# A change to a kernel

A Trainium2 kernel in Tile. Each change is traced through the code before it is run; then its result is given, and at the end why.

## The inputs

From the reference program:

~~~python
D_MODEL = 1024
BATCH = 1
SEQ = 2048
DEPTH = 1
GRID_W = 64
NA_W = D_MODEL // 2
NA_HEAD_DIM = 64
NA_HEADS = NA_W // NA_HEAD_DIM
NA_KH = 8
NA_KW = 16
ML_W = D_MODEL // 2
ML_HEADS = 4
ML_HEAD_DIM = ML_W // ML_HEADS
MIX_W = NA_W + ML_W
ML_CHUNK = 64
CONV_W = 5
EPS = 1e-6
IN_SPLITS = (NA_W,) * 4 + (ML_W,) * 5 + (ML_HEADS,) * 4
IN_W = 4 * NA_W + 5 * ML_W + 4 * ML_HEADS
kernel_name = 'hybrid_natten2d_bimlstm_block'
_drawn_inputs = setup_inputs
def setup_inputs(seed: int = 0) -> dict:
    key = jax.random.key(seed)
    ks = jax.random.split(key, 14)
    D = D_MODEL
    x = jax.random.normal(ks[0], (BATCH, SEQ, D), jnp.float32)
    c = jax.random.normal(ks[1], (BATCH, D), jnp.float32)
    w_ada = jax.random.normal(ks[2], (DEPTH, D, 3 * D), jnp.float32) * (0.5 * D ** -0.5)
    b_ada = jax.random.normal(ks[3], (DEPTH, 3 * D), jnp.float32) * 0.02
    norm_w = 1.0 + 0.1 * jax.random.normal(ks[4], (DEPTH, D), jnp.float32)
    w_in = jax.random.normal(ks[5], (DEPTH, D, IN_W), jnp.float32) * (D ** -0.5)
    n_main = 4 * NA_W + 5 * ML_W
    fgate_base = jnp.linspace(3.0, 6.0, ML_HEADS, dtype=jnp.float32)
    gk = jax.random.split(ks[6], 5)
    b_in = jnp.concatenate([
        0.02 * jax.random.normal(gk[0], (DEPTH, n_main), jnp.float32),
        0.1 * jax.random.normal(gk[1], (DEPTH, ML_HEADS), jnp.float32),
        fgate_base + 0.1 * jax.random.normal(gk[2], (DEPTH, ML_HEADS), jnp.float32),
        0.1 * jax.random.normal(gk[3], (DEPTH, ML_HEADS), jnp.float32),
        fgate_base + 0.1 * jax.random.normal(gk[4], (DEPTH, ML_HEADS), jnp.float32),
    ], axis=-1)
    conv_w = jax.random.normal(ks[7], (DEPTH, CONV_W, 2 * ML_W), jnp.float32) * (CONV_W ** -0.5)
    conv_b = 0.02 * jax.random.normal(ks[8], (DEPTH, 2 * ML_W), jnp.float32)
    rpb = 0.1 * jax.random.normal(ks[9], (DEPTH, NA_HEADS, 2 * NA_KH - 1, 2 * NA_KW - 1), jnp.float32)
    ml_norm_w = 1.0 + 0.1 * jax.random.normal(ks[10], (DEPTH, ML_W), jnp.float32)
    w_out = jax.random.normal(ks[11], (DEPTH, MIX_W, D), jnp.float32) * (MIX_W ** -0.5)
    final_norm_w = 1.0 + 0.1 * jax.random.normal(ks[12], (D,), jnp.float32)
    return {'x': x, 'c': c, 'w_ada': w_ada, 'b_ada': b_ada, 'norm_w': norm_w, 'w_in': w_in,
            'b_in': b_in, 'conv_w': conv_w, 'conv_b': conv_b, 'rpb': rpb, 'ml_norm_w': ml_norm_w,
            'w_out': w_out, 'final_norm_w': final_norm_w}
def setup_inputs(seed=0):
    import zlib
    import numpy as np
    out = dict(_drawn_inputs(seed))
    spreads = {}
    factors = {'b_ada': 3.871, 'norm_w': 2.874, 'conv_b': 49.926, 'rpb': 8.0, 'ml_norm_w': 3.844}
    for name, (base, spread) in spreads.items():
        noise = np.random.default_rng([zlib.crc32(name.encode()), seed]).standard_normal(out[name].shape)
        drawn = base * np.exp(spread * noise) if base else spread * noise
        out[name] = __import__('jax').numpy.asarray(drawn.astype(out[name].dtype))
    for name, factor in factors.items():
        out[name] = (out[name] * factor).astype(out[name].dtype)
    return out
~~~

## The kernel

This version passes the check below. Parts that the changes do not touch are left out, as marked.

~~~python
import itertools
from contextlib import ExitStack
import concourse.bass as bass
import concourse.tile as tile
from concourse import mybir
from concourse.masks import make_identity
F32 = mybir.dt.float32
F32R = mybir.dt.float32r
AF = mybir.ActivationFunctionType
ALU = mybir.AluOpType
PSUM = bass.MemoryType.PSUM
DRAM = bass.MemoryType.DRAM
P = 128
D = 1024
T = 2048
KT = D // P
NG = 4
GT = 512
# ... lines 19 to 47 left out
class Kernel:
# ... lines 49 to 73 left out
    def scratch(self):
# ... lines 75 to 83 left out
        self.d_wo = d.tile([KT, P, D], F32, name="d_wo")
# ... lines 85 to 91 left out
    def constants(self):
# ... lines 93 to 103 left out
        self.gT = c.tile([P, KT], F32, name="gT")
        self.shT = c.tile([P, KT], F32, name="shT")
# ... lines 106 to 113 left out
    def phase1(self):
# ... lines 115 to 119 left out
        self.hhi, self.hlo = [], []
# ... lines 121 to 130 left out
        for nm, pl in (("a", wa), ("b", wb)):
            self.wslot.append(tuple(pl.tile([P, KT, 272 if nm == "a" else 256], F32R, name=f"w{part}_{nm}") for part in ("hi", "lo")))
# ... lines 133 to 139 left out
        self.pp = self.pool(ps1a, "pp", bufs=4, space=PSUM)
        self.tp = self.pool(ps1a, "tp", bufs=3, space=PSUM)
        self.sp = self.pool(ps1a, "sp", bufs=1, space=PSUM)
# ... lines 143 to 156 left out
    def token_tiles(self, g):
        for part, held in (("hi", self.hhi), ("lo", self.hlo)):
            held.append(self.hpools[g].tile([P, KT, GT], F32R, tag=f"h{part}{g}", name=f"h{part}{g}"))
    def stage_tile(self, name):
        self.stages.reverse()
        return self.stages[1].tile([P, 1032], F32, tag="st", name=name).rearrange("p (o c) -> p o c", o=4)
    def load_w(self, blk, slot, halves=(0, 1)):
        for part in self.raw_w(blk, slot, halves):
            part()
    def raw_w(self, blk, slot, halves=(0, 1)):
        nc = self.nc
        hi, lo = self.wslot[slot]
        def part(half):
            raw = self.raw.tile([P, 4, 256], F32, tag=f"raw{half}", name=f"raw_{blk}_{half}")
            nc.sync.dma_start(raw, self.w_main[blk, :, 4 * half : 4 * half + 4, :])
            ks = slice(4 * half, 4 * half + 4)
            def run(eng=nc.gpsimd):
                nc.scalar.activation(hi[:, ks, :256], raw, AF.Copy)
                step = eng.tensor_tensor(lo[:, ks, :256], raw, hi[:, ks, :256].bitcast(F32), ALU.subtract)
                if blk > 2 and eng is nc.vector:
                    self.behind(step, self.evicted)
            return run
        return [part(half) for half in halves]
    def start(self, left):
        nc = self.nc
        ada_s = ExitStack()
        ada = self.pool(ada_s, "ada", bufs=1)
        xp = self.xpool
        cact = ada.tile([P, KT], F32, name="cact")
        bias = ada.tile([P, 24], F32, name="bada")
        nw = ada.tile([P, KT], F32, name="nw")
        xt, xs = {}, {}
        def load_x(tt):
            g, j = divmod(tt, 4)
            if g in (1, 2):
                if j == 0:
                    xs[g] = self.hpools[g + 1].tile([P, 4, D], F32, tag=f"hhi{g + 1}", name=f"xs_{g}")
                t = xs[g][:, j, :]
            else:
                t = xp.tile([P, D], F32, tag="x", bufs=4, name=f"x_{tt}")
            nc.sync.dma_start(t, self.x[tt * P : (tt + 1) * P, :])
            xt[tt] = t
        def square(tt, ssq):
            junk = xp.tile([P, D], mybir.dt.bfloat16, tag="junk", bufs=1, name=f"junk_{tt}")
            nc.scalar.activation(junk, xt[tt], AF.Square, accum_out=ssq[:, tt % 4 : tt % 4 + 1])
        def roots(tts, ssq):
            rst = xp.tile([P, 4], F32, tag="rst", bufs=2, name=f"rst_{tts[0]}")
            nc.vector.tensor_scalar(ssq, ssq, 1.0 / D, EPS, ALU.mult, ALU.add)
            self.rsqrt(xp, rst, ssq, f"x{tts[0]}")
            return rst
        def scale_x(tt, rst):
            r = rst[:, tt % 4 : tt % 4 + 1]
            if tt < 4:
                nc.scalar.activation(xt[tt], xt[tt], AF.Copy, scale=r)
            else:
                nc.vector.tensor_scalar(xt[tt], xt[tt], r, None, ALU.mult)
        def ada_load(e, kt):
            w = sums[e, kt] = ada.tile([P, 2, 256], F32, tag="wada", bufs=12, name=f"wada_{e}_{kt}")
            src = self.w_ada[kt * P : (kt + 1) * P, 0 : 2 * D].rearrange("p (a c) -> p a c", a=2)
            nc.sync.dma_start(w, src[:, :, e * 256 : (e + 1) * 256])
        def added(e, left, right):
            for j in range(4):
                left_tile = left[:, j // 2, (j % 2) * P : (j % 2 + 1) * P]
                groups[e] -= 1
                nc.tensor.matmul(mods[e][:, j : j + 1], left_tile, right, start=False, stop=groups[e] == 0)
        def opened(e):
            groups[e] = 4 * (1 + len(direct[e]))
            mods[e] = self.sp.tile([P, 4], F32, tag="sp", name=f"mod_{e}")
            nc.tensor.matmul(mods[e], self.ident, bias[:, 4 * e : 4 * e + 4], start=True, stop=False)
        def summed(e, kt):
            w, c = sums.pop((e, kt)), cact[:, kt : kt + 1]
            if kt in direct[e]:
                added(e, w, c)
            elif kt == 0:
                acc[e] = ada.tile([P, 2, 256], F32, tag="acc", bufs=2, name=f"acc_{e}")
                nc.vector.tensor_scalar(acc[e], w, c, None, ALU.mult)
            else:
                nc.vector.scalar_tensor_tensor(acc[e], w, c, acc[e], ALU.mult, ALU.add)
            next(stream, None)
        def total(e):
            added(e, acc.pop(e), self.ones[:, 0:1])
        def columns(e):
            ks, ps = slice(2 * e, 2 * e + 2), mods.pop(e)
            for j in range(2):
# ... lines 241 to 247 stand in the diff
            if k not in tps:
                tps[k] = self.tp.tile([P, GT], F32, tag="tp", name=f"tp_0_{k}")
            for tt in tts:
                nc.tensor.transpose(tps[k][:, tt * P : (tt + 1) * P], xt[tt][:, k * P : (k + 1) * P], self.ident)
        def first_h(k):
            hi = self.hhi[0][:, k, :]
            tp = tps.pop(k)
            h = xp.tile([P, GT], F32, tag="h", bufs=2, name=f"h_0_{k}")
            for dst in (hi, h):
                nc.scalar.activation(dst, tp, AF.Identity, bias=self.shT[:, k : k + 1], scale=self.gT[:, k : k + 1])
            return lambda: nc.vector.tensor_tensor(self.hlo[0][:, k, :], h, hi.bitcast(F32), ALU.subtract)
        def make_h(tiles, k):
            g, o = divmod(tiles[0], 4)
            n = len(tiles) * P
            tp = self.tp.tile([P, GT], F32, tag="tp", name=f"tp_{tiles[0]}_{k}")[:, :n]
            for j, tt in enumerate(tiles):
                nc.tensor.transpose(tp[:, j * P : (j + 1) * P], xt[tt][:, k * P : (k + 1) * P], self.ident)
            hi, lo = (part[g][:, k, o * P : o * P + n] for part in (self.hhi, self.hlo))
            nc.scalar.activation(hi, tp, AF.Identity, bias=self.shT[:, k : k + 1], scale=self.gT[:, k : k + 1])
            h = xp.tile([P, GT], F32, tag="h", bufs=2, name=f"h_{tiles[0]}_{k}")[:, :n]
            nc.vector.tensor_scalar(h, tp, self.gT[:, k : k + 1], self.shT[:, k : k + 1], ALU.mult, ALU.add)
            nc.gpsimd.tensor_tensor(lo, h, hi.bitcast(F32), ALU.subtract)
        four = [0, 1, 2, 3]
        raws = []
        def loads():
            for e in range(4):
                for kt in range(KT):
                    ada_load(e, kt)
                    yield
                if e == 1:
                    raws.extend(self.raw_w(0, 0, (1,)))
        stream = loads()
        nc.gpsimd.memset(self.big, BIG)
        nc.scalar.dma_start(cact, self.cT)
        for tt in four:
            load_x(tt)
        nc.scalar.activation(cact, cact, AF.Silu)
        nc.scalar.dma_start(bias, self.b_ada)
        nc.scalar.dma_start(nw, self.norm_w)
        raws.extend(self.raw_w(0, 0, (0,)))
        rg = xp.tile([P, KT, 16], F32, name="rg")
        nc.sync.dma_start(rg, self.w_gate)
        for _ in range(12):
            next(stream)
        hi, lo = self.wslot[0]
        ssq = xp.tile([P, 4], F32, tag="ssq", bufs=2, name="ssq")
        for tt in four:
            square(tt, ssq)
        rst = roots(four, ssq)
        dense = self.pp.tile([P, GT], F32, tag="pp", name="dense")
        for n in range(24):
            nc.tensor.matmul(dense[:, :240], self.ident, self.big, start=True, stop=True)
        opened(0)
        for kt in (0, 2):
            summed(0, kt)
# ... lines 303 to 309 stand in the diff
        for tt in four:
            scale_x(tt, rst)
        for kt in (4, 5, 6, 7):
            summed(0, kt)
        for tt in four:
            for k in range(2):
                turned(k, (tt,))
            if tt < 2:
                summed(0, 2 * tt + 1)
            filler(4)
        total(0)
        columns(0)
        turned(2)
        filler(6)
        first = self.vo_first(0)
        for e in range(4):
            k = 2 * e
            rest = [kt for kt in range(KT) if e < 3 and kt not in direct[e + 1]]
            early = [first_h(k), first_h(k + 1)]
            for n, kt in enumerate(rest):
                summed(e + 1, kt)
                if n in ((2, 4), (2, 4), (4, 6))[e]:
                    early.pop(0)()
                if e == 1 and n == 4:
                    raws[1](nc.vector)
            for fn in early:
                fn()
            if e == 2:
                for _ in stream:
                    pass
                parts = self.raw_w(1, 1)
                nc.sync.dma_start(self.bgate, self.b_row[0:1, 1536:1552].broadcast_to([P, 16]))
                self.load_bias(0)
                self.load_bias(1)
                parts[0](nc.vector)
            def finish():
# ... lines 346 to 358 stand in the diff
        for tt in range(4, 8):
            load_x(tt)
        parts[1]()
        ada_s.close()
        self.hpools[3] = self.pool(left, "ht3", bufs=1)
        for tt in range(8, 12):
            load_x(tt)
        self.small_loads()
        for tt in range(12, 16):
            load_x(tt)
        def next_h(tiles):
            yield
            yield
            for k in (0, 2):
                make_h(tiles, k)
                make_h(tiles, k + 1)
                yield
        def next_w():
            for part in self.raw_w(2, 0):
                yield
                part()
        fills = self.table_fills()
        self.chain = iter(())
        for g in range(NG):
            now = [4 * g + j for j in range(4)]
            tiles = [tt + 4 for tt in now] if g < NG - 1 else []
            ssq = xp.tile([P, 4], F32, tag="ssq", bufs=2, name=f"ssq_{g}") if tiles else None
            if g:
                for k, _ in enumerate(self.vo_first(g)):
                    if k < 3:
                        make_h(now, k + 5)
                    if k == 2:
                        self.flush()
                        next(fills, None)
                    if k >= 4 and tiles:
                        square(tiles[k - 4], ssq)
            else:
                for tt in tiles:
                    square(tt, ssq)
            self.vo_group(0, 0, g, True)
            if tiles:
                rst = roots(tiles, ssq)
                for tt in tiles:
                    scale_x(tt, rst)
            if tiles:
                if g:
                    self.token_tiles(g + 1)
                self.chain = next_h(tiles)
            else:
                self.load_bias(2)
                self.chain = next_w()
            self.vo_group(1, 1, g)
            for _ in self.chain:
                pass
            if tiles:
                make_h(tiles, 4)
            if g == 1:
                self.scale_bias()
            for _ in range(2 if g < NG - 1 else 0):
                next(fills, None)
        for _ in fills:
            pass
        self.flush()
    def gate_row(self, pool):
        nc = self.nc
        cact = pool.tile([P, KT], F32, name="cact2")
        nc.sync.dma_start(cact, self.cT)
        nc.scalar.activation(cact, cact, AF.Silu)
        acc = [self.dec_tile(pool, f"gsum_{j}") for j in range(2)]
        nc.sync.dma_start(self.d_fnw, self.fnw)
        parts = {}
        def load(kt):
            parts[kt] = [self.dec_tile(pool, f"ga_{kt}_{j}") for j in range(2)]
            for j, t in enumerate(parts[kt]):
                nc.sync.dma_start(t, self.w_ada[kt * P : (kt + 1) * P, 2 * D + j * GT : 2 * D + (j + 1) * GT])
        for kt in range(2):
            load(kt)
        yield
        for kt in range(KT):
            for j, t in enumerate(parts.pop(kt)):
                a = acc[j]
                if kt == 0:
                    step = nc.vector.tensor_scalar(a, t, cact[:, kt : kt + 1], None, ALU.mult)
                else:
                    step = nc.vector.scalar_tensor_tensor(a, t, cact[:, kt : kt + 1], a, ALU.mult, ALU.add)
                self.behind(step, self.evicted)
            if kt + 2 < KT:
                load(kt + 2)
            yield
        rows = [self.dec_tile(pool, f"grow_{j}")[0:1] for j in range(2)]
        for j, row in enumerate(rows):
            nc.sync.dma_start(row, self.b_gate[:, j * GT : (j + 1) * GT])
            ps = self.sp.tile([P, GT], F32, tag="sp", name=f"gp_{j}")
            nc.tensor.matmul(ps[0:1, :], self.ones[:, 0:1], acc[j], start=True, stop=True)
            yield
            nc.vector.tensor_add(row, row, ps[0:1, :])
            nc.sync.dma_start(self.d_gate[:, j * GT : (j + 1) * GT], row)
        yield
    def gate_both(self, pool):
        row = self.gate_row(pool)
        next(row)
        for n, _ in enumerate(self.gate_chain(pool, self.gates)):
            yield
            if n % 2:
                next(row, None)
        for _ in row:
            yield
    def dec_tile(self, pool, name):
        return pool.tile([P, GT], F32, tag="decs", bufs=6, name=name)
    def mm3(self, ps, lhi, llo, rhi, rlo):
        nc = self.nc
        for k in range(KT):
            nc.tensor.matmul(ps, lhi(k), rhi(k), start=(k == 0), stop=False)
            nc.tensor.matmul(ps, lhi(k), rlo(k), start=False, stop=False)
            self.mark = nc.tensor.matmul(ps, llo(k), rhi(k), start=False, stop=(k == KT - 1))
    def tok_tile(self, ps, slot, tt, width=256):
        g, o = divmod(tt, 4)
        hi, lo = slot
        self.mm3(
            ps,
            lambda k: self.hhi[g][:, k, o * P : (o + 1) * P],
            lambda k: self.hlo[g][:, k, o * P : (o + 1) * P],
            lambda k: hi[:, k, :width],
            lambda k: lo[:, k, :width],
        )
    def ch_tile(self, ps, slot, sub, g, patch=False):
        hi, lo = slot
        self.mm3(
            ps,
            lambda k: hi[:, k, sub * P : (sub + 1) * P],
            lambda k: lo[:, k, sub * P : (sub + 1) * P],
            lambda k: self.htok(self.hhi, g, k, patch),
            lambda k: self.htok(self.hlo, g, k, patch),
        )
    def htok(self, h, g, k, patch):
        return grid_rows(h[g][:, k, :]) if patch else h[g][:, k, :]
    def nav_group(self, blk, slot, g):
        nc = self.nc
        c0 = (blk - 4) * 256
        st = self.stage_tile(f"stv_{blk}_{g}")
        for o in range(4):
            ps = self.pp.tile([P, GT], F32, tag="pp", name=f"pv_{blk}_{g}_{o}")
            self.tok_tile(ps[:, :256], self.wslot[slot], 4 * g + o)
            self.evicted = nc.vector.tensor_add(st[:, o, :256], ps[:, :256], self.brows[blk % 2])
            next(self.chain, None)
            if o == 1:
                self.flush()
        dst = self.d_vna[g * GT : (g + 1) * GT, c0 : c0 + 256].rearrange("(o p) c -> p o c", p=P)
        self.defer(lambda: nc.sync.dma_start(dst, st[:, :, :256]))
    def load_bias(self, blk):
        self.nc.sync.dma_start(self.brows[blk % 2], self.b_row[0:1, 256 * blk : 256 * blk + 256].broadcast_to([P, 256]))
    def vo_first(self, g):
# ... lines 511 to 524 stand in the diff
        st = self.stage_tile(f"stvo_{h}_{g}")
        nc.gpsimd.memset(st[:, :, 128:129], 1.0)
        brow = self.brows[h % 2]
        width = 272 if h == 0 else 256
        for o in range(4):
            tt = 4 * g + o
            if first:
                ps = self.firsts[o]
            else:
                ps = self.pp.tile([P, GT], F32, tag="pp", name=f"pvo_{h}_{tt}")
                self.tok_tile(ps[:, :width], self.wslot[slot], tt, width)
            pair = st[:, o].rearrange("p (j c) -> p j c", j=2)[:, :, 0:128]
            self.evicted = nc.vector.tensor_add(pair, ps[:, 0:256].rearrange("p (j c) -> p j c", j=2), brow.rearrange("p (j c) -> p j c", j=2))
            if h == 0:
                nc.vector.tensor_add(self.gates[:, :, tt], ps[:, 256:272], self.bgate)
            next(self.chain, None)
            if o == 1:
                self.flush()
        nc.scalar.activation(st[:, :, 129:257], st[:, :, 129:257], AF.Sigmoid)
        dst = self.d_ck[h, 4 * g : 4 * g + 4, :, 128:385].rearrange("o p c -> p o c")
        self.defer(lambda: nc.sync.dma_start(dst, st[:, :, 0:257]))
    def tables_begin(self, pool):
        nc = self.nc
        r = pool.tile([NH * 15, 31], F32, name="rneg")
        nc.sync.dma_start(r, self.rpb.rearrange("h a b -> (h a) b"))
        nc.vector.tensor_scalar(r, r, -1.0, None, ALU.mult)
        nc.sync.dma_start(self.d_rneg.rearrange("h a b -> (h a) b"), r)
        for e in self.d_e:
            n = e.shape[-1] * 15 // 2
            dst = e.rearrange("h c a k -> (h c) (a k)").rearrange("p (j n) -> p j n", j=2)
            nc.sync.dma_start(dst, self.big[:, :n].unsqueeze(1).broadcast_to([P, 2, n]))
    def tables_columns(self, ct):
        nc = self.nc
        c0 = (0, 16, 48)[ct]
        k0 = (0, 8, 40)[ct]
        for i in range(16):
            c = c0 + i
            start = min(max(c - 8, 0), GRID_W - 16)
            dx = start - c + 15
            nc.sync.dma_start(self.d_e[ct][:, i, :, start - k0 : start - k0 + 16], self.d_rneg[:, :, dx : dx + 16])
    def table_fills(self):
        nc = self.nc
        for ct in range(3):
            for rt in range(3):
                t = self.d_t[rt][ct]
                n = t.shape[-1]
                dst = t.rearrange("h q k -> (h q k)").rearrange("(p j k) -> p j k", p=P, j=16)
                nc.sync.dma_start(dst, self.big[:, : n // 2].unsqueeze(1).broadcast_to([P, 16, n // 2]))
                yield
    def tables_rows(self, ct, rt):
        nc = self.nc
        nk = (24, 32, 24)[ct]
        pr = (0, 1, 3)[rt]
        t = self.d_t[rt][ct]
        for r in range(8):
            row = 8 * pr + r
            start = min(max(row - 4, 0), ROWS - 8)
            dy = start - row + 7
            j0 = (start - PR_R0[pr]) * nk
            nc.sync.dma_start(
                t[:, r * 16 : (r + 1) * 16, j0 : j0 + 8 * nk],
                self.d_e[ct][:, :, dy : dy + 8, :].rearrange("h c a k -> h c (a k)"),
            )
    def tok_blocks(self, chain_pool):
        self.wide = chain_pool.tile([P, 2 * D], F32, name="wide")
        self.chain = itertools.chain(self.gate_both(chain_pool), self.decays(chain_pool))
        order = [2, 3, 4, 5]
        next(self.chain)
        self.tables_begin(chain_pool)
        for n, blk in enumerate(order):
            parts = self.raw_w(blk + 1, (blk + 1) % 2)
            if blk < 5:
                self.load_bias(blk + 1)
            for g in range(NG):
                if blk < 4:
                    self.vo_group(blk, blk % 2, g)
                else:
                    self.nav_group(blk, blk % 2, g)
                if g in (1, 2):
                    parts[g - 1](self.nc.vector)
# ... lines 605 to 609 left out
    def gate_chain(self, pool, gates):
# ... lines 611 to 617 left out
        def transposed(src, name):
            ps = self.sp.tile([P, GT], F32, tag="sp", name=f"ps_{name}")
# ... lines 620 to 639 left out
        fw, bw = slice(0, 64), slice(64, 128)
# ... lines 641 to 649 left out
        for j, src in enumerate((b, ml)):
            nc.vector.tensor_copy(ends[fw, j : j + 1], src[fw, CH - 1 : CH])
            nc.vector.tensor_copy(ends[bw, j : j + 1], src[bw, 0:1])
        ps = self.sp.tile([P, GT], F32, tag="sp", name="ps_ends")
# ... lines 654 to 656 left out
        line = lambda i, n: self.wide[0:1, i * CH : (i + n) * CH]
# ... lines 658 to 678 left out
        ps2 = self.sp.tile([P, GT], F32, tag="sp", name="ps_cols")
# ... lines 680 to 704 left out
        for i, (name, src) in enumerate((("g", g), ("w", w_r), ("inter", in_r), ("guard", gu_r))):
# ... lines 706 to 709 left out
    def decays(self, pool):
# ... lines 711 to 716 left out
        tiles = {}
# ... lines 718 to 734 left out
        for n in range(len(groups) + 3):
            for step, fn in ((3, raised), (2, masked), (0, load)):
                if 0 <= n - step < len(groups):
                    fn(n - step)
            yield
    def gated_out(self, pool):
# ... lines 741 to 743 left out
        halves = [(k, slice(j * GT, (j + 1) * GT)) for k in range(KT) for j in range(2)]
        raws = {}
        def load(n):
            k, cs = halves[n]
            raws[n] = pool.tile([P, GT], F32, tag="wraw", bufs=2, name=f"wraw_{n}")
# ... lines 749 to 752 left out
        for n, (k, cs) in enumerate(halves):
# ... lines 754 to 760 left out
    def conv_blocks(self, pool):
# ... lines 762 to 765 left out
        for i, (blk, kind, pair) in enumerate(order):
# ... lines 767 to 775 left out
            for sub in range(2):
                ct = 2 * pair + sub
                bias = self.bcol[:, (12 if kind == "q" else 16) + ct : (13 if kind == "q" else 17) + ct]
                for g in range(NG):
                    ps = self.pp.tile([P, GT], F32, tag="pp", name=f"pc_{blk}_{sub}_{g}")
                    self.ch_tile(ps, self.wslot[slot], sub, g)
                    last, u = u if g else None, pool.tile([P, GT + 4], F32, tag="u", bufs=4, name=f"u_{blk}_{sub}_{g}")
                    nc.scalar.activation(u[:, 2 : GT + 2], ps, AF.Identity, bias=bias)
                    if g == 0:
                        nc.vector.memset(u[:, 0:2], 0.0)
                    else:
                        nc.vector.tensor_copy(u[:, 0:2], last[:, GT : GT + 2])
                        nc.vector.tensor_copy(last[:, GT + 2 : GT + 4], u[:, 2:4])
                    if g == NG - 1:
                        nc.vector.memset(u[:, GT + 2 : GT + 4], 0.0)
# ... lines 791 to 805 left out
    def conv_group(self, pool, u, kind, ct, g):
        nc = self.nc
        yield
        acc = pool.tile([P, GT], F32, tag="acc", bufs=5, name=f"acc_{kind}_{ct}_{g}")
        cc = ct + (0 if kind == "q" else 4)
        for j in range(5):
            src, w = u[:, j : GT + j], self.cw[:, cc, j : j + 1]
# ... lines 813 to 825 left out
        ps = self.tp.tile([P, GT], F32, tag="tp", name=f"kt_{ct}_{g}")
# ... lines 827 to 832 left out
    def nq_load(self, i, s):
        nc = self.nc
        raw = self.raw.tile([P, 4, 256], F32, tag="raw0", name=f"rawq_{i}").rearrange("p a b -> p (a b)").rearrange("p (k c) -> p k c", k=KT)
        src = self.w_main[10 + s // 2].rearrange("p k c -> p (k c)")[:, (s % 2) * D : (s % 2 + 1) * D]
        nc.sync.dma_start(raw, src.rearrange("p (k c) -> p k c", k=KT))
        return i, s, raw
    def nq_split(self, i, s, raw):
        nc = self.nc
        hi, lo = self.wslot[0]
        cs = slice((i % 2) * P, (i % 2 + 1) * P)
        if s < 12:
            nc.scalar.activation(hi[:, :, cs], raw, AF.Copy)
            nc.gpsimd.tensor_tensor(lo[:, :, cs], raw, hi[:, :, cs].bitcast(F32), ALU.subtract)
        else:
            nc.scalar.activation(hi[:, :, cs], raw, AF.Copy, scale=-0.125)
            nc.vector.scalar_tensor_tensor(lo[:, :, cs], raw, -0.125, hi[:, :, cs].bitcast(F32), ALU.mult, ALU.subtract)
    def nq_gen(self):
# ... lines 850 to 852 left out
        turns = [(s, both) for s in (0, 1, 2, 3)] + [(s, upper) for s in (4, 5, 6, 7, 8, 9, 10, 11, 12, 14, 13, 15)]
        turns += [(s, lower) for s in (8, 9, 10, 11, 4, 5, 6, 7)]
        turns += [(15, (1, 0)), (14, (1, 0)), (13, (1,)), (12, (1, 0)), (13, (0,))]
        order = [(i, s, g) for i, (s, gs) in enumerate(turns) for g in gs]
        needs = [i for i, (s, gs) in enumerate(turns) if i == 1 or i > 1 and s != turns[i - 2][0]]
        raw = self.nq_load(needs[0], turns[needs[0]][0])
        late, parity = [], False
        for i, s, g in order:
# ... lines 861 to 865 left out
            ps = self.pp.tile([P, GT], F32, tag="pp", name=f"pq_{s}_{g}")
            for k in range(KT):
                w1, w2 = whi[:, k, off : off + P], wlo[:, k, off : off + P]
                for n, (w, h) in enumerate(((w1, self.hhi), (w1, self.hlo), (w2, self.hhi))):
                    self.mark = nc.tensor.matmul(patch_ps(ps) if patch else ps, w, self.htok(h, g, k, patch), start=(k == 0 and n == 0), stop=(k == KT - 1 and n == 2))
# ... lines 871 to 873 left out
                    if i == len(turns) - 1 and k % 2 and n == 2:
                        self.lastload(k // 2)
                    if k == 2 and n == 0:
                        if needs and needs[0] == i + 1:
                            needs.pop(0)
                            self.nq_split(*raw)
                            if needs:
                                raw = self.nq_load(needs[0], turns[needs[0]][0])
                    if k < KT - 1 or n < 2:
                        yield
            if kind == "k" and g in lower:
                hv, lv = (self.kk[ct][:, e * T + g * GT : e * T + (g + 1) * GT] for e in range(2))
# ... lines 886 to 901 left out
            else:
                nc.scalar.activation(hv, ps, AF.Identity, bias=bias)
                nc.vector.scalar_tensor_tensor(lv, ps, bias, hv.bitcast(F32), ALU.add, ALU.subtract)
                for e, part in enumerate((hv, lv)):
# ... lines 906 to 908 left out
                    else:
                        dst = self.d_kna[e, ct * P : (ct + 1) * P, g * GT : (g + 1) * GT].rearrange("p (a q) -> p a q", a=4)
# ... lines 911 to 928 left out
    def phase1b(self, left, right):
# ... lines 930 to 934 left out
        self.pp = self.pool(pps, "pp2", bufs=2, space=PSUM)
        self.ms = self.pool(self.pss, "ms", bufs=1, space=PSUM)
        self.fill, self.left, self.queue = self.nq_gen(), 16 * NG * KT * 3, []
# ... lines 938 to 942 left out
        self.norms, self.turns, self.ends, self.stores = [], [], [], []
# ... lines 944 to 951 left out
        for j, (steps, cur) in enumerate(passes):
# ... lines 953 to 960 left out
    def close(self):
        self.last_z()
        while self.norms or self.turns or self.ends or self.stores:
# ... lines 964 to 969 left out
    def kk_jobs(self):
        flat = lambda t: t.rearrange("p a b -> p (a b)")
        self.kk = [flat(t) for g in (3, 2) for t in (self.hhi[g], self.hlo[g])]
# ... lines 973 to 976 left out
    def behind(self, step, other):
        order = mybir.DependencyInfo(mybir.DependencyClass.NoSync, mybir.DependencyReason.DATA)
        self.tc.add_manual_dep(step.ins, other.ins.name, order, reason="order alone")
# ... lines 980 to 983 left out
    def close_step(self):
# ... lines 985 to 988 left out
        while self.turns:
            self.turns.pop(0)()
# ... lines 991 to 995 left out
    def ml_pass1(self, ml, h):
        nc = self.nc
        self.st = [[None] * NC for _ in range(2)]
        tiles, sides = {}, {}
# ... lines 1000 to 1020 left out
        for k, c in enumerate(order):
# ... lines 1022 to 1026 left out
            kt = tiles.pop(k)[:, 0:128]
            for d, w in sorted(sides[k].items()):
                nc.tensor.matmul(dc[:, d, :129], kt, w, start=True, stop=True)
# ... lines 1030 to 1042 left out
        for part in (range(NC // 2, NC - 4), range(NC - 4, NC - 1)):
            self.flush(2)
            self.close_step()
            for i in part:
                for d, c in enumerate((i, NC - 1 - i)):
# ... lines 1048 to 1050 left out
    def ml_pass2(self, ml, h):
# ... lines 1052 to 1123 left out
        def normalise(c):
# ... lines 1125 to 1130 left out
            self.turns.append(lambda: turn(c))
        def turn(c):
# ... lines 1133 to 1138 left out
        def end(c, ps):
            gi, o = divmod(c, 4)
            ts = slice(o * 32, (o + 1) * 32)
            nc.vector.scalar_tensor_tensor(zt[gi][:, :, ts], ps.rearrange("p (a q) -> p a q", a=4), self.mlw[:, h : h + 1], zt[gi][:, :, ts], ALU.mult, ALU.mult)
# ... lines 1143 to 1190 left out
    def phase2(self):
# ... lines 1192 to 1194 left out
        wohi = [flat(self.hhi[g])[:, k * D : (k + 1) * D] for g in (0, 1) for k in range(4)]
        wolo = [flat(self.hlo[g])[:, k * D : (k + 1) * D] for g in (0, 1) for k in range(4)]
# ... lines 1197 to 1201 left out
        pos = {b: i for i, b in enumerate(patches)}
        b0, last_b = patches[0], patches[-1]
        after = dict(zip(patches, patches[1:]))
# ... lines 1205 to 1257 left out
        def load_x(b):
            pr, pc = divmod(b, 4)
            src = xg[8 * pr : 8 * pr + 8, 16 * pc : 16 * pc + 16, :]
            if b == last_b:
                L[b]["x"] = [p.tile([P, 512], F32, tag="v", bufs=6, name=f"xr_{b}_{i}") for i in range(2)]
                for i, x in enumerate(L[b]["x"]):
# ... lines 1264 to 1271 left out
        for u, (b, ct) in enumerate(units):
# ... lines 1273 to 1289 left out
        def scores(pair):
            made = {}
            for u in pair:
# ... lines 1293 to 1295 left out
                rs = slice(PR_R0[pr], PR_R0[pr] + nr)
                cs = slice(PC_C0[pc], PC_C0[pc] + nkc)
                keys = [kk[ct][:, e * T : (e + 1) * T].rearrange("p (r c) -> p r c", c=GRID_W)[:, rs, cs] for e in range(2)]
                made[u] = [pS.tile([P, 512], F32, tag="pS", name=f"pS_{u}_{j}")[:, :nk] for j in range(2)]
                for n, (e, f) in enumerate(((0, 0), (1, 0), (0, 1))):
                    for j, ps in enumerate(made[u]):
                        js = slice(j * HD, (j + 1) * HD)
                        o = ps.rearrange("p (r c) -> p r c", c=nkc)
                        nc.tensor.matmul(o, q[js, e, c, :], keys[f][js], start=(n == 0), stop=(n == 2))
            for u in pair:
# ... lines 1306 to 1308 left out
                for j, ps in enumerate(made[u]):
# ... lines 1310 to 1324 left out
        def turned(u, j):
            pr, pc, nr, nkc, nk, rpc, nch = geo[units[u][0]]
            cs = rpc * nkc
            ps = pT.tile([P, 4, P], F32, tag="pT", name=f"pT_{u}_{j}")
            for i in range(nch):
                nc.tensor.transpose(ps[:cs, i, :], U[u][j][:, i * cs : (i + 1) * cs], self.ident)
            t = p.tile([P, 4, P], F32, tag="pt", bufs=4, name=f"pt_{u}_{j}")
            nc.scalar.activation(t[:cs, :nch, :], ps[:cs, :nch, :], AF.Copy)
            U[u][j] = t
# ... lines 1334 to 1356 left out
        def mix_low(b, half):
            split.add((b, half))
            hi, lo = (part[:, 4 * half : 4 * half + 4, :] for part in mix_parts(b))
            nc.vector.tensor_tensor(lo, mix_source(b, half), hi.bitcast(F32), ALU.subtract)
        def outproj(b):
            lb = L[b]
            hi, lo = mix_parts(b)
            end = b not in after
            pieces = [slice(0, 512), slice(512, 768), slice(768, 1024)] if end else [slice(0, 512), slice(512, 1024)]
# ... lines 1366 to 1372 left out
            for i, ks in parts:
# ... lines 1374 to 1376 left out
                    ys[i] = self.pp.tile([P, 512], F32, tag="pp", name=f"y_{b}_{i}")[:, : cs.stop - cs.start]
# ... lines 1378 to 1381 left out
                for k in ks:
                    for n, (m, w) in enumerate(((hi, wohi), (hi, wolo), (lo, wohi))):
# ... lines 1384 to 1439 left out
        pbuf = [few.tile([P, 512], F32, tag=tag, bufs=bufs, name=f"pbuf_{i}") for i, (tag, bufs) in enumerate((("hm", 2), ("hm", 2), ("zt", 1)))]
# ... lines 1441 to 1475 left out
        def step():
# ... lines 1477 to 1487 left out
        def slot(m):
# ... lines 1489 to 1503 left out
            if not new:
                mixed(b, 1)
                mixed(b, 0)
                for _ in range(2):
                    self.pump(12)
                    finish()
                    step()
                return
            fills = [8, 7, 7, 7, 7] if m < 3 else [6, 5, 5, 4, 4]
            for n in range(-1, 4):
                if n >= 0:
                    turned(new[n // 2], n % 2)
                    if n % 2:
                        step()
# ... lines 1518 to 1552 left out
def layout(inputs):
# ... lines 1554 to 1564 left out
    w3 = w_in.reshape(KT, P, -1).transpose(1, 0, 2)
    def block(n):
        w = w3[:, :, blocks[n]]
        return w if n < 10 else w.reshape(P, KT, 2, P).transpose(0, 2, 1, 3).reshape(P, KT, 2 * P)
    got = {
        "x": a["x"][0],
        "cT": a["c"][0].reshape(KT, P).T,
        "w_ada": a["w_ada"][0],
        "b_ada": a["b_ada"][0].reshape(24, P)[[8 * (j % 4 // 2) + j // 4 * 2 + j % 2 for j in range(16)] + list(range(16, 24))].T,
        "norm_w": a["norm_w"][0].reshape(KT, P).T,
# ... lines 1575 to 1583 left out
        "w_out": a["w_out"][0].reshape(KT, P, D).transpose(1, 0, 2),
# ... lines 1585 to 1587 left out
def kernel(**inputs):
# ... lines 1589 to 1600 left out
    for i, (shape, dtype) in enumerate(_OUTS):
# ... lines 1602 to 1607 left out
~~~

## The check

Each version is built for the chip and then run in the instruction-level simulator with its race detector on. The run must end, and the outputs must be finite and agree with the reference within bounds. A version can fail by a data race, a semaphore race, a deadlock, NaN or inf, wrong values, a read of memory that it has not written, or a refusal by the build. The simulator fills memory that was never written with NaN and refuses most reads of bytes that still belong to an earlier tile. Tile gives a tile its slot at its first write; tiles of one tag take their slots in the order in which the code first writes them, while other ready work may be reordered; a deadlock over slots is found when the kernel is built.

## Change 1, to the kernel above

~~~diff
--- before.py
+++ after.py
@@ -241,7 +241,7 @@
                 k = slice(2 * e + j, 2 * e + j + 1)
                 nc.scalar.activation(self.gT[:, k], ps[:, 2 + j : 3 + j], AF.Identity, bias=nw[:, k], scale=nw[:, k])
             nc.scalar.activation(self.shT[:, ks], ps[:, 0:2], AF.Copy)
-        direct = {0: (1, 3), 1: (1,), 2: (1,), 3: (1,)}
+        direct = {0: (1, 3), 1: (1,), 2: (1,), 3: ()}
         sums, acc, groups = {}, {}, {}
         tps, mods = {}, {}
         def turned(k, tts=(0, 1, 2, 3)):
@@ -303,7 +303,7 @@
         raws[0](nc.vector)
         nc.scalar.activation(hi[:, :, 256:], rg, AF.Copy)
         nc.vector.tensor_tensor(lo[:, :, 256:], rg, hi[:, :, 256:].bitcast(F32), ALU.subtract)
-        def filler(n):
+        def filler(n, dense=dense):
             for i in range(n):
                 nc.tensor.matmul(dense[:, :256], hi[:, i % 4, :P], hi[:, i % 4, :256], start=True, stop=True)
         filler(8)
@@ -346,13 +346,17 @@
                 total(e + 1)
                 columns(e + 1)
             next(first)
-            if k + 3 < KT:
+            if k + 3 < KT and e < 2:
                 turned(k + 3)
+            if e == 0:
+                filler(8, self.sp.tile([P, GT], F32, tag="sp", name="dense_1"))
             if e < 3:
                 opened(e + 1)
-                summed(e + 1, direct[e + 1][0])
-            if e < 3:
+                for kt in direct[e + 1]:
+                    summed(e + 1, kt)
                 finish()
+            if e == 2:
+                turned(k + 3)
             next(first)
             if k + 4 < KT:
                 turned(k + 4)
@@ -511,14 +515,12 @@
         hi, lo = self.wslot[0]
         self.firsts = [self.pp.tile([P, GT], F32, tag="pp", name=f"pvo_0_{4 * g + o}") for o in range(4)]
         for k in range(KT):
-            for o, ps in enumerate(self.firsts):
-                ts = slice(o * P, (o + 1) * P)
-                a = self.hhi[g][:, k, ts]
-                for n, w in enumerate((hi, lo)):
-                    self.nc.tensor.matmul(ps[:, :272], a, w[:, k, :], start=(k == 0 and n == 0), stop=False)
-            for o, ps in enumerate(self.firsts):
-                b = self.hlo[g][:, k, o * P : (o + 1) * P]
-                self.nc.tensor.matmul(ps[:, :272], b, hi[:, k, :], start=False, stop=(k == KT - 1))
+            turns = [((o, 0), (o, 1)) for o in range(4)] + [((o, 2),) for o in range(4)]
+            if k == KT - 1:
+                turns = [((o, 0), (o, 1), (o, 2)) for o in range(4)]
+            for o, n in (step for turn in turns for step in turn):
+                h = (self.hhi, self.hhi, self.hlo)[n][g][:, k, o * P : (o + 1) * P]
+                self.nc.tensor.matmul(self.firsts[o][:, :272], h, (hi, lo, hi)[n][:, k, :], start=(k == 0 and n == 0), stop=(k == KT - 1 and n == 2))
             yield
     def vo_group(self, h, slot, g, first=None):
         nc = self.nc
~~~

### Trace

1. The diff, hunk by hunk.
- Hunk 1: `direct[3]` goes from `(1,)` to `()`; touches `groups[3]`, `rest` at e=2, tags `wada`, `acc`, PSUM `mods[3]`.
- Hunk 2: `filler` takes its PSUM target as an argument, default the old `dense`.
- Hunk 3: `turned(7)` at e=2 moves after `finish()`; a new `filler(8, ...)` at e=0 writes a new tile `dense_1` of tag `sp` (pool `sp`, bufs=1); `summed` of the direct chunks becomes a loop.
- Hunk 4: matmul order in `vo_first` changes for k=7; touches `self.firsts` (four `pp` banks) and start/stop flags.

2. Hunk 1, the accumulation count. `opened(3)` sets `groups[3] = 4 * (1 + len(direct[e]))` = 4. The loop `for kt in direct[e + 1]` makes no trip at e=2. `total(3)` calls `added` once: four matmuls, `groups` 3, 2, 1, 0, so `stop` falls on j=3. The opening matmul has `start=True` over all four columns of `mods[3]`, and the four that follow add onto columns whose bits it set. For e+1 = 1 and 2 the loop makes one trip, kt=1, `groups` = 8, consumed 4 + 4. The counts agree.

3. Are all eight chunks of block 3 summed? At e=2 `rest` is now kt 0..7. kt=0 writes `acc[3]` by `tensor_scalar`, kt 1..7 add by `scalar_tensor_tensor`. kt=1 moves from a matmul with `cact[:, 1:2]` to the Vector path; `total` then sums over partitions with `self.ones[:, 0:1]`. The value is the same sum. The `early` positions (4, 6) both lie within n = 0..7, so both lambdas run. At e=3 `rest` is empty through `e < 3`, and `direct[4]` is never looked up.

4. Is each `sums[e, kt]` traced before it is popped? Twelve `next(stream)` calls load items 0..11 (item = 8e + kt), and each `summed` loads one more. Block 0's eight calls bring the total to 20, block 1's to 28. Block 2's first four reach 32, the fifth ends the generator. Block 3 needs items 24..31, all loaded before e=2 begins. `sums.pop((3, 1))` finds its tile.

5. `wada` slots, bufs=12. Item i+12 needs a slot released by an earlier item's reader. Items 24..31 need items up to 19 released, that is block 2 kt 0..3, including (2,1), which TensorE reads after `opened(2)` in e=1. The Vector reads of block 3 are traced in e=2, after `columns(2)`. Item 25, (3,1), was formerly read by TensorE late and is now read by Vector in order; no load follows item 31, so no load waits on block 3's readers. No cycle forms through `wada`. The tag `acc`, bufs=2: `acc_3` needs `acc_1` released by `total(1)` in e=0, far earlier.

6. Hunk 2. The default argument binds the `pp` tile `dense`. The calls `filler(8)`, `filler(4)`, `filler(6)` all come before the first `next(first)`, so `dense` has its last access before the fourth tile of `self.firsts` needs its slot (bufs=4). The new call does not touch `dense`, so the `pp` count stays at four live tiles.

7. Hunk 3, the new tile. `dense_1` is [P, 512] fp32, 2048 bytes a partition, one bank. `mod_e` is [P, 4], padded to one bank, and later tiles of tag `sp` (`gp_j`, `ps_ends`) are already [P, GT]. PSUM total: 4 + 3 + 1 = 8 banks, unchanged. Operands: `hi[:, i % 4, :P]` stationary and `hi[:, i % 4, :256]` moving, float32r in SBUF, output 256 fp32 columns. With i = 0..7, `i % 4` gives k 0..3, written by `raws[0](nc.vector)` before the loop; half 1 (`raws[1]`, at e=1) is not read. Each matmul has `start=True, stop=True`, so no unwritten PSUM is accumulated on, and nothing reads the result.

8. Does the single `sp` slot deadlock? Order of first writes: `mod_0`, `dense_1`, `mod_1`, `mod_2`, `mod_3`. `mod_0` is released after `columns(0)` reads it on ScalarE, before the loop. `dense_1` then takes the slot; its eight matmuls depend only on `hi` half 0. TensorE neighbours: before it the k=0 matmuls and `turned(3)`, after it `opened(1)`. `opened(1)` needs the slot, freed when those eight matmuls end; none of them depends on anything after `mod_1`.

9. Do the filler's `start=True` matmuls clear bits of an open group? The Trainium skill, "PSUM — Partial Sum Buffer", states that such a matmul clears the bits of the whole bank that holds its output, and only that bank. The open groups are the four `firsts` in `pp` banks; `tps[2]` and `tps[3]` sit in `tp` banks. The `sp` bank holds no open group between `columns(0)` and `opened(1)`. `opened(1)` reopens with `start=True`, overwriting four columns of filler data and setting their bits, so `mod_1` begins from the bias.

10. The `tp` slots, bufs=3. Before the loop: `tp_0_0`, `tp_0_1`, `tp_0_2`. e=0: `first_h(0)`, `first_h(1)` free two, then `turned(3)`, `turned(4)`. e=1: reads 2, 3, writes 5, 6. e=2: reads 4, 5, writes 7; the old test `k + 3 < KT` gave 7 < 8, now excluded by `e < 2` and supplied by `if e == 2`. e=3: `first_h(6)`, `first_h(7)` pop tiles that exist; k+3 = 9 and k+4 = 10 fail their tests. `turned(7)` is traced once and before `tps.pop(7)`. Its slot needs `first_h(4)`, which needs `columns(2)` of e=1. It reads `xt[0..3]`, still live; `load_x(4..7)` goes to `xs[1]`.

11. Hunk 4, k = 0..6: turns give (0,0), (0,1), (1,0), (1,1) ... (3,1), then (0,2) ... (3,2). n=0 is hhi by hi, n=1 hhi by lo, n=2 hlo by hi, the old order. `start` holds at k=0, n=0, once per bank o. k=7: for each o the three products in a row, `stop` at n=2. Each bank receives 24 matmuls, first with start, last with stop. Width 272 matches `hi[:, k, :]` of slot "a". One `yield` per k remains, so eight `next(first)` calls in the loop and `enumerate(self.vo_first(g))` for g = 1..3 see eight steps. At g=0, `hlo[0][:, 7]` is traced by `for fn in early` before both `next(first)` of e=3. For g≥1, `make_h(now, 7)` is traced at step k=2, ahead of the k=7 matmuls.

12. Weighing. No step reached a fault. The riskiest new access is the filler into the one-slot `sp` bank between `mod_0` and `mod_1`; it is closed by `columns(0)` preceding it and by `start=True` in `opened`. A small doubt stays over a build check on a PSUM tile without a reader in that pool, which the printed lines cannot settle. The version should build, run and match the reference.

Verdict before the run: it passes the check (chance of passing: 90 in 100).

### Result

The version passed the check. It also gave the right result on a Trainium2 chip.

## Why change 1 passed

A near version deadlocked:

~~~text
DeadlockException: Deadlock detected!
Tile pvo_0_3_372 (needed by I-379, InstMatmult from kernel.py::525) is waiting for a slot of tag 'pp' of pool 'pp' (bufs=4); all of that tag's slots are held by dense_219, pvo_0_0_369, pvo_0_1_370, pvo_0_2_371.
Tile wada_3_6_451 (needed by I-452, InstDMACopy from kernel.py::216) is waiting for a slot of tag 'wada' of pool 'ada' (bufs=12); all of that tag's slots are held by wada_1_1_191, wada_2_1_281, wada_2_4_347, wada_2_5_350, wada_2_6_353, wada_2_7_357, wada_3_0_360, wada_3_1_364, wada_3_2_367, wada_3_3_396, wada_3_4_445, wada_3_5_448.
[cut]
~~~

From that version to this one:

~~~diff
--- before.py
+++ after.py
@@ -304,5 +304,5 @@
         nc.scalar.activation(hi[:, :, 256:], rg, AF.Copy)
         nc.vector.tensor_tensor(lo[:, :, 256:], rg, hi[:, :, 256:].bitcast(F32), ALU.subtract)
-        def filler(n):
+        def filler(n, dense=dense):
             for i in range(n):
                 nc.tensor.matmul(dense[:, :256], hi[:, i % 4, :P], hi[:, i % 4, :256], start=True, stop=True)
@@ -349,13 +349,11 @@
             if k + 3 < KT and e < 2:
                 turned(k + 3)
+            if e == 0:
+                filler(8, self.sp.tile([P, GT], F32, tag="sp", name="dense_1"))
             if e < 3:
                 opened(e + 1)
                 for kt in direct[e + 1]:
                     summed(e + 1, kt)
-                if e == 0:
-                    filler(7)
                 finish()
-                if e == 0:
-                    filler(8)
             if e == 2:
                 turned(k + 3)
~~~

The riskiest place was the extra filler at e=0, traced after the first `next(first)`. By then `vo_first` has begun writing four tiles of tag `pp`, each open until k=7, in a pool with `bufs=4`. Tile frees a slot only after every access of its tile.

The near version's `filler(7)` and `filler(8)` at e=0 still wrote `dense`. The message shows the result: `pvo_0_3_372`, needed by I-379, waits for a `pp` slot, and the four slots are held by `dense_219` and `pvo_0_0` to `pvo_0_2`, so five tiles want four slots. `dense` cannot be freed before those fillers run. They likely stand behind I-379 on TensorE, though the printed message does not name them. The `wada_3_6_451` wait is likely a consequence. The build found the cycle, so no program reached a chip.

In this version `def filler(n, dense=dense)` lets the late call write `dense_1` of tag `sp`, and the last access of `dense` stays `filler(6)`, before `self.vo_first(0)`. The one `sp` slot is free after `columns(0)`. The eight matmuls read only k 0..3 of `hi`, and `opened(1)` restarts the bank with `start=True`. The deciding rule comes from the code (`bufs=4`) and the message.

The trace in hindsight. Step 6 decided it: every use of `dense` precedes the first `next(first)`, so `pp` holds four live tiles. Steps 8 and 9 closed the `sp` slot and its bits. Step 5 is false in one place: items 24..31 do not need items up to 19, (2,1) among them, to be released. A load takes any freed slot of the tag, so item 31 needs any twenty earlier items released. The message shows `wada_3_5_448` (item 29) holding a slot while `wada_1_1_191` and `wada_2_1_281` still hold theirs. The step's conclusion, no cycle through `wada` in this version, stands. The pass settles the doubt of step 12: the build accepts `dense_1`, a PSUM tile with no reader.

To carry over. When filler matmuls are added after long-lived accumulation tiles have opened, count the live tiles of the target's tag against `bufs` at that point. A late write extends the old tile's life and can keep the last accumulator from getting a slot.
